# A change to a kernel

A Trainium2 kernel in raw Bass. Each change is traced through the code before it is run; then its result is given, and at the end why.

## The inputs

From the reference program:

~~~python
D_MODEL = 1024
BATCH = 1
SEQ = 512
DEPTH = 2
HEAD_DIM = 64
NSA_HEADS = 16
NSA_GROUPS = 2
NSA_HPG = NSA_HEADS // NSA_GROUPS
NSA_WIDTH = NSA_HEADS * HEAD_DIM
CMP_BLOCK = 32
CMP_STRIDE = 16
CMP_HIDDEN = 2 * HEAD_DIM
SEL_BLOCK = 64
SEL_TOPK = 8
WINDOW = 512
SEL_Q_BLOCK = 64
FOX_HEADS = 16
FOX_WIDTH = FOX_HEADS * HEAD_DIM
Q_BLOCK = 128
ROPE_THETA = 10000.0
RMS_EPS = 1e-6
NEG_INF = -1e30
FORCED_SCORE = 1e4
SPLITS = (
    NSA_WIDTH,
    3 * 2 * NSA_GROUPS * HEAD_DIM,
    3 * NSA_HEADS,
    NSA_WIDTH,
    FOX_WIDTH,
    FOX_WIDTH,
    FOX_WIDTH,
    FOX_HEADS,
    FOX_WIDTH,
    2 * D_MODEL,
)
IN_COLS = sum(SPLITS)
kernel_name = 'nsa_fox_gated_hybrid'
_drawn_inputs = setup_inputs
def setup_inputs(seed: int = 0) -> dict:
    key = jax.random.key(seed)
    ks = jax.random.split(key, 14)
    f32 = jnp.float32
    def nrm(k, shape, scale):
        return jax.random.normal(k, shape, f32) * scale
    return {
        'x': nrm(ks[0], (BATCH, SEQ, D_MODEL), 1.0),
        'norm_g': 1.0 + nrm(ks[1], (DEPTH, D_MODEL), 0.01),
        'w_in': nrm(ks[2], (DEPTH, D_MODEL, IN_COLS), D_MODEL ** -0.5),
        'b_forget': jax.random.uniform(ks[3], (DEPTH, FOX_HEADS), f32, 1.0, 5.0),
        'cmp_pe_k': nrm(ks[4], (DEPTH, CMP_BLOCK, HEAD_DIM), 0.1),
        'cmp_w1_k': nrm(ks[5], (DEPTH, CMP_BLOCK * HEAD_DIM, CMP_HIDDEN), (CMP_BLOCK * HEAD_DIM) ** -0.5),
        'cmp_w2_k': nrm(ks[6], (DEPTH, CMP_HIDDEN, HEAD_DIM), CMP_HIDDEN ** -0.5),
        'cmp_pe_v': nrm(ks[7], (DEPTH, CMP_BLOCK, HEAD_DIM), 0.1),
        'cmp_w1_v': nrm(ks[8], (DEPTH, CMP_BLOCK * HEAD_DIM, CMP_HIDDEN), (CMP_BLOCK * HEAD_DIM) ** -0.5),
        'cmp_w2_v': nrm(ks[9], (DEPTH, CMP_HIDDEN, HEAD_DIM), CMP_HIDDEN ** -0.5),
        'w_proj_nsa': nrm(ks[10], (DEPTH, NSA_WIDTH, D_MODEL), NSA_WIDTH ** -0.5),
        'w_proj_fox': nrm(ks[11], (DEPTH, FOX_WIDTH, D_MODEL), FOX_WIDTH ** -0.5),
        'w_out': nrm(ks[12], (DEPTH, D_MODEL, D_MODEL), D_MODEL ** -0.5),
        'final_g': 1.0 + nrm(ks[13], (D_MODEL,), 0.01),
    }
def setup_inputs(seed=0):
    import zlib
    import numpy as np
    out = dict(_drawn_inputs(seed))
    spreads = {}
    factors = {'norm_g': 8.0,
     'cmp_pe_k': 8.0,
     'cmp_w1_k': 2.826,
     'cmp_w2_k': 2.778,
     'cmp_pe_v': 4.951,
     'final_g': 5.485}
    for name, (base, spread) in spreads.items():
        noise = np.random.default_rng([zlib.crc32(name.encode()), seed]).standard_normal(out[name].shape)
        drawn = base * np.exp(spread * noise) if base else spread * noise
        out[name] = __import__('jax').numpy.asarray(drawn.astype(out[name].dtype))
    for name, factor in factors.items():
        out[name] = (out[name] * factor).astype(out[name].dtype)
    return out
~~~

## The kernel

This version passes the check below. Parts that the changes do not touch are left out, as marked.

~~~python
from contextlib import ExitStack
import numpy as np
import concourse.bass as bass
from concourse import mybir
F32 = mybir.dt.float32
F32R = mybir.dt.float32r
ALU = mybir.AluOpType
ACT = mybir.ActivationFunctionType
AX_X = mybir.AxisListType.X
P = 128
T = 512
D = 1024
DEPTH = 2
HD = 64
HEADS = 16
PAIRS = HEADS // 2
GROUPS = 2
KT = D // P
QT = T // P
CMP_BLOCK, CMP_STRIDE = 32, 16
N_CMP = (T - CMP_BLOCK) // CMP_STRIDE + 1
N_PAD = 32
GF = 4 * HEADS
CJ = CMP_BLOCK // 2
# ... lines 25 to 42 left out
U_CYCLE, U_MERGE, U_OUT, U_ALL = 10, 56, 88, 96
# ... lines 44 to 49 left out
GAINS, PLACES = (DEPTH + 1) * KT, 2 * DEPTH * CJ
# ... lines 51 to 63 left out
    def __init__(self, last=False):
        self.last = last
# ... lines 66 to 82 left out
        self.l, self.i, self.g, self.first, self.last = l, i, g, first, last
# ... lines 84 to 110 left out
def bass_trunk(nc, x, norm_g, w_in, b_forget, pe_k, w1_k, w2_k, pe_v, w1_v, w2_v, w_nsa, w_fox,
               w_out, final_g, rope_c, rope_s, out):
    ctx = ExitStack()
    with ctx:
# ... lines 115 to 121 left out
        u_hi = sb("u_hi", [P, KT, T], F32R)
# ... lines 123 to 131 left out
        ident = sb("ident", [P, P])
# ... lines 133 to 137 left out
        gains = sb("gains", [P, GAINS + PLACES])
        squared = sb("squared", [P, QT])
        rstd_t = sb("rstd_t", [P, QT])
        b_f = sb("b_f", [P, DEPTH])
# ... lines 142 to 170 left out
        with ExitStack() as own_place:
            scope.append(own_place)
            xT = sb("xT", [P, KT, T])
# ... lines 174 to 220 left out
        with ExitStack() as own:
# ... lines 222 to 225 left out
            x_nat = sb("x_nat", [P, QT, D])
            o_nat = sb("o_nat", [P, QT, D])
            o_t = sb("o_t", [P, 2, T])
            gain_rows = sb("gain_rows", [P, P])
            scope.pop()
        c_pe = gains[:, GAINS:GAINS + PLACES].rearrange("p (a l j) -> p a l j", a=2, l=DEPTH)
        gf_raw = o_t[:, 0, :].rearrange("p (k c) -> p k c", k=KT)
        x_dram = nc.dram_tensor("x_scratch", [P, KT, T], F32, kind="Internal").ap()
        f_dram = nc.dram_tensor("f_scratch", [HEADS, 2, T], F32R, kind="Internal").ap()
        acc = [psum(f"acc{n}", [P, T]) for n in range(2)]
        scores = [psum(f"scores{n}", [P, T]) for n in range(2)]
        turned = [psum(f"turned{n}", [P, T]) for n in range(2)]
# ... lines 238 to 243 stand in the diff
        kf_first = sem("kf_first")
        gains_landed = sem("gains_landed")
        places_landed = sem("places_landed")
        places_turned = sem("places_turned")
        places_done = sem("places_done")
        gains_turned = sem("gains_turned")
        gains_done = sem("gains_done")
        x_landed = [sem(f"x_landed{n}") for n in range(4)]
        x_turned = sem("x_turned")
        x_done = sem("x_done")
# ... lines 254 to 260 stand in the diff
        w_hi_done = sem("w_hi_done")
        w_lo_done = sem("w_lo_done")
        unit_mm = sem("unit_mm")
        sq_done = sem("sq_done")
        sq_added = sem("sq_added")
# ... lines 266 to 272 left out
        u_hi_done = sem("u_hi_done")
        u_lo_done = [sem("u_lo_even"), sem("u_lo_odd")]
# ... lines 275 to 286 left out
        c_raw_done = sem("c_raw_done")
# ... lines 288 to 360 left out
        def cycles(eng, l, body, unrolled=False):
# ... lines 362 to 371 left out
            body(Cycle(l, PAIRS - 1, 1, last=True))
# ... lines 373 to 380 left out
        def gain(n, k):
            return gains[:, KT * n + k:KT * n + k + 1]
# ... lines 383 to 386 left out
        def strided(pt, half, first, n):
            ap = pt[:, half, first:first + 384 * n] if first + 384 * n <= PT_COLS else None
            if ap is not None:
# ... lines 390 to 392 left out
        def turned_tiles(s, qt):
            bank = turned[s % 2][:, 0:P * (qt + 1)]
# ... lines 395 to 397 left out
        def _(sp):
            def load(src, l, col, width, half, par, free=None):
                sp.wait_ge(w_lo_done, 2 * half + par + 1 if free is None else free)
                apart(sp)
                sp.dma_start(w_raw[:, par:par + 1, :, 0:width],
                             src[:, bass.ds(l, 1), :, bass.ds(col, width)]).then_inc(w_landed[par], 16)
# ... lines 404 to 411 left out
            for n in range(4):
# ... lines 413 to 415 left out
                sp.dma_start(x_nat[:, :, cols], x[0].rearrange("(i p) d -> p i d", p=P)[:, :, cols]
                             ).then_inc(x_landed[n], 16)
            for l in range(DEPTH):
# ... lines 419 to 445 left out
                half, last = base + U_CYCLE // 2 + 3 * (PAIRS - 1), P * (PAIRS - 1)
                load(w_view, l, C_QB + last, P, half, 0)
                load(w_view, l, C_KB + last, P, half, 1)
                load(w_view, l, C_VB + last, P, half + 1, 0)
                load(w_view, l, C_ZB + last, P, half + 1, 1)
# ... lines 451 to 475 left out
        def _(pool):
            pool.memset(ident[:, :], 0.0).then_inc(consts, 1)
            pool.memset(ones[:, :], 1.0).then_inc(consts, 1)
            pool.wait_ge(consts, 2)
            pool.affine_select(out=ident[:, :], in_=ident[:, :], compare_op=ALU.not_equal, fill=1.0,
# ... lines 481 to 503 left out
            def rotate(l, n, src, to=q_rope):
# ... lines 505 to 510 left out
                pool.tensor_tensor(to[:, :], src[:, :], cosT[:, :], ALU.mult).then_inc(rope_parts, 1)
# ... lines 512 to 554 left out
            def scale_step(pair, s):
# ... lines 556 to 560 left out
                if branch is None:
# ... lines 562 to 566 left out
            def body(cycle):
# ... lines 568 to 576 left out
                at(CYCLE_STEPS + 1 if cycle.last else 16 + LAG_PV + 2, lambda: gate_output(cycle.nsa))
                if cycle.last:
                    at(CYCLE_STEPS + LAG_PV, lambda: gate_output(cycle.fox))
                else:
                    at(plan.end[2] + 4, lambda: q_sin(l * 10 + 3 + i))
                    at(plan.end[2] + 5, lambda: q_sum(l * 10 + 3 + i))
                for s in range(max([plan.slots] + [k + 1 for k in todo])):
                    if s < plan.slots and s - LAG_SCALE < CYCLE_STEPS and cycle.step(s - LAG_SCALE):
                        scale_step(*cycle.step(s - LAG_SCALE))
# ... lines 586 to 591 stand in the diff
                pool.dma_start(x_dram, xT[:, :, :]).then_inc(x_saved, 16)
                pool.wait_ge(x_saved, 16 * (l + 1))
                apart(pool)
                pool.memset(c_blk[:, :, :, :, N_CMP:N_PAD].rearrange("p a j g n -> p (a j g) n"),
                            0.0).then_inc(pads, 1)
# ... lines 597 to 619 left out
                pool.dma_start(xT[:, :, :], x_dram).then_inc(x_back, 16)
        @block.scalar
        def _(act):
            elsewhere = [0]
            def split_hi(half, par, width=P, wait=True):
                act.wait_ge(w_landed[par], 16 * (half + 1 - elsewhere[0]))
                if wait:
                    act.wait_ge(unit_mm, 2 * half + par - 1)
                act.activation(w_hi[:, par, :, 0:width], w_raw[:, par, :, 0:width],
                               ACT.Copy).then_inc(w_hi_done, 1)
            def square(n, k):
                act.wait_ge(x_done, X_DVE + KT * (n - 1) + k + 1)
# ... lines 632 to 639 stand in the diff
                act.wait_ge(var_done, n + 1)
                to = rstd_t if n == 0 else rstd
                act.activation(to[:, :], to[:, :], ACT.Sqrt).then_inc(std_done, 1)
            def swap_copy(c, places=range(4), c_prev=True, src=q_raw):
                if 0 in places:
# ... lines 645 to 647 left out
                for n in places:
                    to = 32 * (n ^ 1)
                    ins = act.activation(q_swap[to:to + 32, :], src[32 * n:32 * n + 32, :], ACT.Copy)
                if 3 in places:
                    ins.then_inc(swap_done, 1)
            def q_round(heads, waits, src=q_rope):
                for s, value in waits:
                    act.wait_ge(s, value)
                for h in heads:
                    ins = act.activation(q_nsa[own(h), h, :], src[own(h), :], ACT.Copy)
                if 1 in heads:
                    ins.then_inc(part_hi_done, 1)
            def qf_round(waits, heads=(0, 1)):
                for s, value in waits:
                    act.wait_ge(s, value)
                for h in heads:
                    ins = act.activation(q_fox[own(h), h, :, :],
                                         qk_raw[own(h), :].unsqueeze(1).broadcast_to([HD, 2, T]), ACT.Copy)
                if 1 in heads:
                    ins.then_inc(part_hi_done, 1)
            def kf_round(waits, heads=(0, 1)):
                for s, value in waits:
                    act.wait_ge(s, value)
                for h in heads:
                    for rows in (own(h), other(h)):
                        ins = act.activation(kf_hi[rows, h, :], qk_raw[own(h), :], ACT.Copy)
# ... lines 674 to 677 left out
            def k_round(src, places, waits):
                for s, value in waits:
                    act.wait_ge(s, value)
                for h, (b, stream) in enumerate(places):
                    for rows in (own(h), other(h)):
                        ins = act.activation(kk_hi[rows, b, stream, :], src[own(h), :], ACT.Copy)
                ins.then_inc(part_hi_done, 1)
            def v_round(n, to):
                act.wait_ge(v_turned, n + 1)
                act.activation(to, misc[:, :].rearrange("p (k s d) -> p s k d", k=QT, s=2),
                               ACT.Copy).then_inc(v_hi_done, 1)
            def z_tanh_of(r, b):
                act.wait_ge(z_raw_done, r + 2)
                act.wait_ge(z_done, r + 1)
                act.activation(z_th[:, :], z_silu[:, b, :], ACT.Tanh, scale=0.5).then_inc(z_th_done, 1)
            def gate_tanh(l, e, par):
                act.wait_ge(m_raw_done, 2 * (KT * l + e) + par + 1)
                act.activation(m_th[:, e % 2, par, :], m_th[:, e % 2, par, :], ACT.Tanh, scale=0.5)\
                    .then_inc(m_th_done, 1)
            def body(cycle):
# ... lines 698 to 701 left out
                for slot, units in plan.begin.items():
                    for u in units:
                        at(slot, lambda u=u: split_hi(*cycle.unit(u + 1)))
                qk = 2 * (l * PAIRS + i)
                if cycle.first or cycle.last:
# ... lines 707 to 710 left out
                if cycle.last:
# ... lines 712 to 716 left out
                if not cycle.last:
# ... lines 718 to 722 left out
                v, z = (2, 3) if cycle.last else (3, 4)
# ... lines 724 to 727 left out
                def exp_step(pair, s):
# ... lines 729 to 731 left out
                    act.activation(prob[:, ring, 0:width], prob[:, ring, 0:width], ACT.Exp,
                                   bias=row_max[:, ring:ring + 1], scale=-1.0,
                                   accum_out=row_sum[:, ring:ring + 1]).then_inc(s_exp, 1)
                def hi_step(pair, s):
# ... lines 736 to 739 left out
                    act.activation(pt_tiles(pt_hi, a, qt), turned_tiles(s, qt), ACT.Copy)\
                        .then_inc(pt_hi_done, 1)
                def lower_half(pair, h):
                    act.wait_ge(pv_mm, pair.a0 + pair.steps // QT // 2 * (h + 1))
                    act.activation(o_low[:, h, :], o_pair[HD:2 * HD, :], ACT.Copy, scale=0.5).then_inc(o_low_done, 1)
# ... lines 745 to 750 left out
                if cycle.last:
# ... lines 752 to 757 left out
                def cmp_exponent():
                    act.wait_ge(cmp_pool, 3 * m + 1)
                    act.activation(pc[:, :, :], pc[:, :, :], ACT.Exp, scale=SCALE).then_inc(cmp_exp, 1)
                def cmp_copy():
                    act.wait_ge(cmp_turned, m + 1)
                    act.activation(pc_t[0:2 * N_PAD, :], misc[0:2 * N_PAD, :], ACT.Copy).then_inc(cmp_pt_hi, 1)
                at(3, cmp_exponent)
                at(6, cmp_copy)
                for s in range(max([plan.slots] + [k + 1 for k in todo])):
                    if s < CYCLE_STEPS:
                        exp_step(*cycle.step(s))
                    if s < plan.slots and s - LAG_TURN < CYCLE_STEPS and cycle.step(s - LAG_TURN):
# ... lines 770 to 801 stand in the diff
                act.activation(gf_w[:, :, 0:GF], gf_raw[:, :, :], ACT.Copy).then_inc(w_hi_done, 2)
                elsewhere[0] += 1
            gf_high(0)
            for n in range(4):
                act.wait_ge(x_landed[n], 16)
            for qt in range(QT - 1):
                act.activation(o_nat[:, qt, :], x_nat[:, qt, :], ACT.Square,
                               accum_out=squared[:, qt:qt + 1]).then_inc(sq_summed, 1)
            for to, src in ((cosT[:, :], rope_c), (sinT[:, :], rope_s)):
                act.dma_start(to, src).then_inc(rope_landed, 16)
# ... lines 812 to 815 left out
            for l in range(DEPTH):
# ... lines 817 to 819 left out
                def compression_source(a):
                    act.wait_ge(c_raw_done, 2 * l + a + 1)
                    for g in range(GROUPS):
                        for par in range(2):
                            src = c_raw[own(g), a, :].rearrange("d (m a) -> d a m", a=2)
                            ins = act.activation(c_src[own(par), a, g, :], src[:, par, :], ACT.Copy)
                    ins.then_inc(c_src_done, 1)
                def compression_tanh(a):
                    act.wait_ge(c_hid_mm, 2 * l + a + 1)
                    act.activation(c_th[:, a, :], turned[a][:, 0:GROUPS * N_PAD], ACT.Tanh, scale=0.5)\
                        .then_inc(c_th_done, 1)
                if l:
                    split_hi(*kv(1))
# ... lines 833 to 835 left out
                split_hi(*kv(4), wait=False)
                act.wait_ge(unit_mm, 2 * half0 + 2)
                split_hi(*kv(5), wait=False)
                act.wait_ge(unit_mm, 2 * half0 + 4)
                act.activation(gf_low[:, :], o_pair[GF:P, :], ACT.Copy).then_inc(gf_low_done, 1)
# ... lines 841 to 843 left out
                act.activation(g_th[:, :], gf[0:3 * HEADS, :], ACT.Tanh, scale=0.5)\
                    .then_inc(g_th_done, 1)
                act.wait_ge(f_step, 6 * l + 2)
                act.activation(f_b[F_ROWS, :], f_b[F_ROWS, :], ACT.Exp, scale=-1.0).then_inc(f_exp, 1)
                split_hi(*kv(6))
# ... lines 849 to 851 left out
                split_hi(*kv(7))
# ... lines 853 to 857 left out
                act.activation(f_hi[F_ROWS, :], f_b[F_ROWS, :], ACT.Copy).then_inc(f_exp, 1)
                compression_tanh(1)
                swap_copy(l * 10 + 2, (0, 1), src=qk_raw)
                split_hi(*kv(8))
                swap_copy(l * 10 + 2, (2, 3), src=qk_raw)
                split_hi(*kv(9))
                k_round(q_rope, [(0, 1), (1, 1)], [(rope_done, l * 10 + 3)])
                split_hi(*kv(10))
# ... lines 866 to 870 left out
                def yt_high(mixer, pieces):
                    for k in pieces:
                        act.activation(yt_hi[mixer][:, k:k + 2, :], y_all[mixer][:, k:k + 2, :],
                                       ACT.Copy).then_inc(yt_hi_done, 1)
                def merged_high(e):
                    act.wait_ge(m_sum_done, KT * l + e + 1)
                    act.activation(m_hi[:, e:e + 1, :], m_sum[:, 0:1, :], ACT.Copy, scale=0.5)\
                        .then_inc(m_hi_done, 1)
                gate_tanh(l, 0, 1)
                split_hi(merge0 + 1, 1)
                act.wait_ge(y_mul, 2 * PAIRS * (l + 1) + 2)
                yt_high(0, (0, 2, 4, 6))
                split_hi(merge0 + 2, 0)
                gate_tanh(l, 1, 0)
                yt_high(1, (0, 2))
                split_hi(merge0 + 2, 1)
                gate_tanh(l, 1, 1)
                yt_high(1, (4, 6))
                split_hi(merge0 + 3, 0)
                merged_high(0)
                for e in range(2, KT):
                    half = merge0 + 2 * e - 1
                    split_hi(half, 1)
                    gate_tanh(l, e, 0)
                    split_hi(half + 1, 0)
                    gate_tanh(l, e, 1)
                    split_hi(half + 1, 1)
                    split_hi(half + 2, 0)
                    merged_high(e - 1)
                split_hi(merge0 + 2 * KT - 1, 1)
                split_hi(merge0 + 2 * KT, 0)
                merged_high(KT - 1)
                out0 = half0 + U_OUT // 2
                def normed(k):
                    square(l + 1, k)
                    if l + 1 < DEPTH:
                        u_high(l + 1, k)
# ... lines 908 to 910 left out
                    act.activation(o_t[:, k % 2, :], xT[:, k, :], ACT.Copy, scale=gain(DEPTH, k)).then_inc(o_t_done, 1)
                def landed_out(k):
                    act.wait_ge(o_turned, k + 1)
                    act.activation(o_nat[:, :, P * k:P * k + P], turned[k % 2][:, :].rearrange("p (q c) -> p q c", q=QT),
                                   ACT.Copy).then_inc(o_copied[k % 2], 1)
                for k in range(KT if l + 1 < DEPTH else KT - 2):
                    split_hi(out0 + (k + 1) // 2, (k + 1) % 2)
# ... lines 918 to 921 left out
                    if l + 1 == DEPTH and k > 2 and k % 2:
                        landed_out(k - 3)
                if l + 1 < DEPTH:
                    normed(KT - 1)
            def last_piece(h, p):
                cols = T_HALF[h]
                act.wait_ge(last_x, 2 * h + p + 1)
                act.wait_ge(sq_added, (KT - 1) * (DEPTH - 1) + KT - 4 + p)
                act.activation(squares[:, p, cols], xT[:, KT - 2 + p, cols], ACT.Square).then_inc(last_sq, 1)
                act.wait_ge(o_turned, KT - 3 + p)
                act.activation(o_t[:, p, cols], xT[:, KT - 2 + p, cols], ACT.Copy, scale=gain(DEPTH, KT - 2 + p)
                               ).then_inc(last_o_t, 1)
            def last_root(h):
                act.wait_ge(var_done, DEPTH + h + 1)
                act.activation(rstd_t[:, 2 * h:2 * h + 2], rstd_t[:, 2 * h:2 * h + 2], ACT.Sqrt).then_inc(std_done, 1)
            def last_scale(h):
                qt, bank = 2 * h + 1, (scores, turned)[h][1]
                act.wait_ge(rstd_t_done, DEPTH + h + 1)
# ... lines 940 to 960 left out
        def _(dve):
# ... lines 962 to 975 left out
            def u_low(n, k, src):
                dve.wait_ge(u_hi_done, KT * n + k + 1)
                dve.scalar_tensor_tensor(u_lo[:, k, :], src, gain(n, k), u_hi[:, k, :],
                                         ALU.mult, ALU.subtract).then_inc(u_lo_done[k % 2], 1)
            def variance(n):
                dve.wait_ge(sq_summed, QT - 1 + n)
                dve.wait_ge(row_squared, 2)
                to, src = (rstd_t, squared) if n == 0 else (rstd, misc)
                dve.tensor_scalar(to[:, :], src[:, :], 1.0 / D, EPS, ALU.mult, ALU.add).then_inc(var_done, 1)
# ... lines 985 to 995 left out
            def raw_of(half, par, c, waits, to=q_raw, bank=None):
# ... lines 997 to 999 left out
                scaled(to[:, :], acc[par][:, :] if bank is None else bank).then_inc(raw_done, 1)
# ... lines 1001 to 1037 left out
            def k_rest(src, places, parts):
                dve.wait_ge(part_hi_done, parts + 1)
                for h, (b, stream) in enumerate(places):
                    for rows in (own(h), other(h)):
                        ins = dve.tensor_tensor(kk_lo[rows, b, stream, :], src[own(h), :],
                                                kk_hi[own(h), b, stream, :], ALU.subtract)
                ins.then_inc(part_lo_done, 1)
            def v_rest(n, to, hi):
                dve.wait_ge(v_hi_done, n + 1)
                dve.tensor_tensor(to, misc[:, :].rearrange("p (k s d) -> p s k d", k=QT, s=2), hi,
# ... lines 1048 to 1052 left out
            def body(cycle):
# ... lines 1054 to 1070 left out
                at(plan.end[0] + (4 if cycle.first or cycle.last else 3), lambda: qf_rest(parts))
                if cycle.last:
# ... lines 1073 to 1076 left out
                if not cycle.last:
# ... lines 1078 to 1081 left out
                v, z = (2, 3) if cycle.last else (3, 4)
# ... lines 1083 to 1090 left out
                if cycle.last:
                    at(plan.end[4] + 1, lambda: gate_of(*cycle.unit(4)[:1], l, 0, 0))
                def max_step(pair, s):
# ... lines 1094 to 1099 left out
                    dve.tensor_tensor_reduce(prob[:, ring, 0:width], scores[s % 2][:, 0:width],
# ... lines 1101 to 1111 left out
                def head_output(pair, h):
                    dve.wait_ge(o_low_done, 2 * pair.r + h + 1)
                    y = y_all[0 if pair.nsa else 1][own(h), bass.ds(pair.i, 1), :]
                    dve.scalar_tensor_tensor(y, o_pair[0:HD, :].unsqueeze(1), 0.5, o_low[:, h:h + 1, :],
# ... lines 1116 to 1122 left out
                if cycle.last:
# ... lines 1124 to 1126 left out
                def cmp_top():
                    dve.wait_ge(cmp_s, m + 1)
                    flat = misc[:, 0:2 * QT * N_PAD].rearrange("p (a n) -> p a n", n=N_PAD)
# ... lines 1130 to 1138 left out
                def cmp_rest():
                    dve.wait_ge(cmp_pt_hi, m + 1)
                    dve.tensor_tensor(pc_t[2 * N_PAD:P, :], misc[0:2 * N_PAD, :], pc_t[0:2 * N_PAD, :],
                                      ALU.subtract).then_inc(cmp_pt_lo, 1)
                cv = o_pair[0:N_PAD, 0:GROUPS * HD].rearrange("n (g d) -> n g d", g=GROUPS)
# ... lines 1144 to 1175 left out
            dve.memset(row_inv[:, 0:1], 0.0).then_inc(w_lo_done, 2)
            dve.memset(row_inv[:, 1:2], 0.0).then_inc(z_done, 1)
            dve.memset(row_sum[:, 1:2], 0.0).then_inc(z_raw_done, 1)
            dve.memset(row_inv[:, 2:3], 0.0).then_inc(y_mul, 2)
            dve.memset(row_inv[:, 3:4], 0.0).then_inc(m_part, 2)
# ... lines 1181 to 1201 stand in the diff
            half0 = 0
            gf_lower()
            for n in range(4):
                dve.wait_ge(x_landed[n], 16)
            dve.tensor_tensor(o_nat[:, QT - 1, :], x_nat[:, QT - 1, :], x_nat[:, QT - 1, :], ALU.mult).then_inc(row_squared, 1)
# ... lines 1207 to 1212 stand in the diff
                    return half0 + n // 2, n % 2
                if l:
                    split_lo(*kv(1))
                    gf_lower()
                variance(l)
# ... lines 1218 to 1220 left out
                def c_raw_of(a):
                    half, par = kv(a)
                    dve.wait_ge(unit_mm, 2 * half + par + 1)
                    scaled(c_raw[:, a, :], acc[par][:, :]).then_inc(c_raw_done, 1)
                def blocks(a):
                    dve.wait_ge(c_src_done, 2 * l + a + 1)
                    dve.wait_ge(places_done, 1)
                    for n in range(CJ // 8):
                        src = c_src[:, a, :, :].rearrange("p g (m r) -> p r g m", r=8)[:, :, :, n:n + N_CMP]
                        pos = c_pe[:, a, l, 8 * n:8 * n + 8].unsqueeze(2).unsqueeze(3)
                        ins = dve.tensor_tensor(c_blk[:, a, 8 * n:8 * n + 8, :, 0:N_CMP], src,
                                                pos.broadcast_to([P, 8, GROUPS, N_CMP]), ALU.add)
                    ins.then_inc(c_blk_done, 1)
                def hidden(a):
                    dve.wait_ge(c_th_done, 2 * l + a + 1)
                    dve.scalar_tensor_tensor(c_hid[:, a, :], c_th[:, a, :], 1.0, turned[a][:, 0:GROUPS * N_PAD],
                                             ALU.add, ALU.mult).then_inc(c_hid_done, 1)
                split_lo(*kv(4))
                if l == 0:
                    dve.wait_ge(rstd_spread, 1)
                    dve.tensor_copy(rstd[:, :], misc[:, :]).then_inc(rstd_done, 1)
# ... lines 1242 to 1246 left out
                dve.tensor_tensor(gf[:, :], o_pair[0:GF, :], gf_low[:, :], ALU.add).then_inc(gf_sum_done, 1)
# ... lines 1248 to 1256 left out
                raw_of(*kv(4), l * 10, [(rope_done, l * 10)] if l else [], bank=scores[0][:, :])
# ... lines 1258 to 1272 left out
                dve.tensor_scalar(gates[:, :, :], misc[:, 0:QT * 3 * HEADS].rearrange("p (q c) -> p q c", q=QT),
# ... lines 1274 to 1290 left out
                ck = scores[0][0:HD, 0:GROUPS * N_PAD].rearrange("d (g n) -> d g n", g=GROUPS)
# ... lines 1292 to 1343 left out
                def residual(k):
                    dve.wait_ge(unit_mm, 2 * half0 + U_OUT + k + 1)
                    dve.tensor_tensor(xT[:, k, :], xT[:, k, :], acc[k % 2][:, :], ALU.add).then_inc(x_done, 1)
                def normed(k):
                    add_squares(l + 1, k)
                    if l + 1 < DEPTH:
                        u_low(l + 1, k, xT[:, k, :])
# ... lines 1351 to 1371 left out
            def last_add(h):
                cols = T_HALF[h]
                dve.wait_ge(last_sq, 2 * h + 1)
                dve.wait_ge(sq_added, (KT - 1) * (DEPTH - 1) + KT - 3)
# ... lines 1376 to 1381 left out
            def last_inverse(h):
                dve.wait_ge(std_done, DEPTH + h + 1)
                dve.reciprocal(rstd_t[:, 2 * h:2 * h + 2], rstd_t[:, 2 * h:2 * h + 2]).then_inc(rstd_t_done, 1)
            def last_scale(h):
                qt, bank = 2 * h, (scores, turned)[h][0]
                dve.wait_ge(rstd_t_done, DEPTH + h + 1)
# ... lines 1388 to 1411 left out
        def _(pe):
            def sum_squares(n):
                pe.wait_ge(sq_added, (KT - 1) * n)
                pe.matmul(misc[:, :], ones[:, :], sq_sum[:, :], start=True, stop=True).then_inc(sq_summed, 1)
# ... lines 1416 to 1420 left out
            def unit_piece(first, last, half, par, width=P, hi=None, lo=None, each_k=None, free=None, bank=None,
                           late_lo=False):
                for n in range(first, last):
# ... lines 1424 to 1430 left out
                    if n == 0:
                        if free is not None:
                            pe.wait_ge(*free)
                    if each_k is not None and which == 0:
                        pe.wait_ge(*each_k(k))
                    w = w_lo if which == 2 else w_hi
                    rhs = (lo if which == 1 else hi)[:, k, :] if hi is not None else \
                        (u_lo if which == 1 else u_hi)[:, k, :]
# ... lines 1439 to 1442 left out
            def bank_read(cycle, u):
# ... lines 1444 to 1451 left out
                if u == 4:
                    return (v_raw_done, l * 10 + 3 + i) if cycle.last else (raw_done, l * 10 + 4 + i)
                return (z_raw_done, r + 3) if cycle.last else (v_raw_done, l * 10 + 3 + i)
            def turn_v(n, src):
                pe.wait_ge(v_raw_done, n + 1)
                for kt in range(QT):
                    ins = pe.transpose(misc[:, P * kt:P * kt + P], src[:, P * kt:P * kt + P], ident[:, :])
                ins.then_inc(v_turned, 1)
            def body(cycle):
# ... lines 1461 to 1465 left out
                extra.setdefault(plan.end[2 if cycle.last else 3] + 2, []).append(turn)
                def score_step(pair, s):
# ... lines 1468 to 1475 left out
                    if not (cycle.first and pair is nsa and s < 2):
                        pe.wait_ge(s_max, pair.s0 + s - 1)
                    to = scores[s % 2][:, 0:n]
# ... lines 1479 to 1482 left out
                def turn_step(pair, s):
                    qt = s % QT
                    pe.wait_ge(s_scaled, pair.s0 + s + 1)
                    if not (cycle.first and pair is nsa and s < 2):
                        pe.wait_ge(pt_lo_done, pair.s0 + s - 1)
                    for kt in range(qt + 1):
                        ins = pe.transpose(turned[s % 2][:, P * kt:P * kt + P],
                                           prob[:, s % SM_RING, P * kt:P * kt + P], ident[:, :])
                    ins.then_inc(s_turned, 1)
                def value_step(pair, a):
                    h, stream, _ = pair.atts()[a]
                    per_head = pair.steps // QT // 2
                    first, last = a % per_head == 0, a % per_head == per_head - 1
# ... lines 1496 to 1498 left out
                    if cycle.first and pair is nsa and a == 0:
# ... lines 1500 to 1502 left out
                    for kt in range(QT):
                        q0 = P * kt
                        v = v_pair[:, pair.g, stream, kt, :] if pair.nsa else v_fox[:, stream, kt, :]
                        for m, pt in enumerate((pt_hi, pt_lo)):
                            ins = pe.matmul(o_pair[:, q0:T], v, pt[:, a % 2, 384 * kt + q0:384 * kt + T],
                                            start=first and (kt, m) == (0, 0),
                                            stop=last and (kt, m) == (QT - 1, 1))
                    ins.then_inc(pv_mm, 1)
                def cmp_scores():
# ... lines 1512 to 1515 left out
                    for qt in range(QT):
                        ins = pe.matmul(misc[:, 64 * qt:64 * qt + 64], q_raw[:, P * qt:P * qt + P],
                                        kcb[:, nsa.g, :], start=True, stop=True)
                    ins.then_inc(cmp_s, 1)
                def cmp_turn():
                    pe.wait_ge(cmp_pool, 3 * nsa.m + 3)
                    apart(pe)
                    for qt in range(QT):
                        ins = pe.transpose(misc[0:2 * N_PAD, P * qt:P * qt + P],
                                           pc[:, 2 * qt:2 * qt + 2, :].rearrange("p h n -> p (h n)"), ident[:, :])
                    ins.then_inc(cmp_turned, 1)
                def cmp_values(h):
                    if h == 0:
                        pe.wait_ge(cmp_pt_lo, nsa.m + 1)
                    pe.matmul(o_pair[:, :], vcb[:, nsa.g, h, :], pc_t[:, :], start=False, stop=False)
# ... lines 1531 to 1553 left out
            def run_in(n):
                for _ in range(n):
                    pe.matmul(x_banks[3][:, 0:P], ones[:, :], ones[:, :], start=True, stop=True)
            pe.wait_ge(consts, 3)
            def first_upper(k):
                pe.wait_ge(w_hi_done, 1)
                pe.wait_ge(u_lo_done[k % 2], k // 2 + 1)
                pe.matmul(acc[0][:, :], w_hi[:, 0, k, :], u_hi[:, k, :], start=(k == 0), stop=False)
                pe.matmul(acc[0][:, :], w_hi[:, 0, k, :], u_lo[:, k, :], start=False, stop=False)
# ... lines 1563 to 1600 stand in the diff
                def hidden(a):
                    pe.wait_ge(c_blk_done, 2 * l + a + 1)
                    for j in range(CJ):
                        ins = pe.matmul(turned[a][:, 0:GROUPS * N_PAD], c_w1[:, a, j, :],
                                        c_blk[:, a, j, :, :].rearrange("p g n -> p (g n)"),
                                        start=(j == 0), stop=(j == CJ - 1))
                    ins.then_inc(c_hid_mm, 1)
                if l:
# ... lines 1609 to 1614 stand in the diff
                    ins = pe.matmul(o_pair[:, :], gf_w[:, k, :], u_lo[:, k, :], start=False, stop=(k == KT - 1))
                ins.then_inc(unit_mm, 2)
                if l == 0:
                    spread_rstd(l)
                kv(4, bank=scores[0])
# ... lines 1620 to 1625 left out
                for i in range(QT):
                    ins = pe.transpose(misc[:, 48 * i:48 * i + 48], g_th[:, P * i:P * i + P],
                                       ident[0:3 * HEADS, 0:3 * HEADS])
# ... lines 1629 to 1635 left out
                pe.matmul(scores[0][0:HD, 0:64], c_w2[:, 0, :], c_hid[:, 0, :], start=True,
                          stop=True).then_inc(c_out_mm, 1)
                pe.wait_ge(c_hid_done, 2 * l + 2)
                for g in range(GROUPS):
                    ins = pe.matmul(o_pair[0:N_PAD, HD * g:HD * g + HD], c_hid[:, 1, N_PAD * g:N_PAD * g + N_PAD],
# ... lines 1641 to 1667 left out
                def turn_out(k):
# ... lines 1669 to 1671 left out
                    for i in range(QT):
                        ins = pe.transpose(turned[k % 2][:, P * i:P * i + P], o_t[:, k % 2, P * i:P * i + P], ident[:, :])
                    ins.then_inc(o_turned, 1)
                for k in range(KT if l + 1 < DEPTH else KT - 2):
                    unit_piece(0, 24, half0 + U_OUT // 2 + k // 2, k % 2, hi=m_hi, lo=m_lo,
                               each_k=(lambda n: (m_lo_done, KT * l + n + 1)) if k == 0 else None,
                               free=(m_part, 2 * KT * (l + 1) + 1 + k) if k < 2 else (x_done, X_DVE + KT * l + k - 1))
                    if l + 1 == DEPTH and k > 1:
                        turn_out(k - 2)
            def last_piece(h, p, first=0, last=24):
                half, cols = half0 + U_OUT // 2 + KT // 2 - 1, T_HALF[h]
                for n in range(first, last):
                    k, which = divmod(n, 3)
                    if n == 0 and h == 0:
                        pe.wait_ge(w_lo_done, 2 * half + p + 3)
                        pe.wait_ge(x_done, X_DVE + KT * (DEPTH - 1) + KT - 3 + p)
# ... lines 1688 to 1693 left out
            def last_sums(h):
                pe.wait_ge(last_added, h + 1)
                pe.wait_ge(var_done, DEPTH + h)
                for qt in (2 * h, 2 * h + 1):
                    pe.matmul(misc[:, qt:qt + 1], sq_sum[:, P * qt:P * qt + P], ones[:, 0:1],
                              start=(qt == 2 * h), stop=False, skip_group_check=True)
                pe.wait_ge(last_sq, 2 * h + 2)
                for qt in (2 * h, 2 * h + 1):
                    ins = pe.matmul(misc[:, qt:qt + 1], squares[:, 1, P * qt:P * qt + P], ones[:, 0:1],
                                    start=False, stop=(qt == 2 * h + 1), skip_group_check=True)
                ins.then_inc(last_summed, 1)
            def last_turns(h):
                pe.wait_ge(last_o_t, 2 * h + 2)
                for n in range(2):
                    qt, bank = 2 * h + n, (scores, turned)[h][n]
                    if h:
                        pe.wait_ge(o_copied[n], KT // 2 - 1)
                    for p in range(2):
                        ins = pe.transpose(bank[:, P * p:P * p + P], o_t[:, p, P * qt:P * qt + P], ident[:, :])
# ... lines 1713 to 1724 left out
_INS = ["x", "norm_g", "w_in", "b_forget", "cmp_pe_k", "cmp_w1_k", "cmp_w2_k", "cmp_pe_v", "cmp_w1_v",
        "cmp_w2_v", "w_proj_nsa", "w_proj_fox", "w_out", "final_g"]
# ... lines 1727 to 1748 left out
~~~

## The check

Each version is built for the chip and then run in the instruction-level simulator with its race detector on. The run must end, and the outputs must be finite and agree with the reference within bounds. A version can fail by a data race, a semaphore race, a deadlock, NaN or inf, wrong values, a read of memory that it has not written, or a refusal by the build. The simulator fills memory that was never written with NaN and refuses most reads of bytes that still belong to an earlier tile.

## Change 1, to the kernel above

~~~diff
--- before.py
+++ after.py
@@ -238,6 +238,7 @@
         o_pair = psum("o_pair", [P, T])
         misc = psum("misc", [P, T])
         x_banks = turned + scores
+        x_places = turned + scores + [o_pair, misc] + turned
         consts = sem("consts")
         consts_dma = sem("consts_dma")
         rope_landed = sem("rope_landed")
@@ -254,7 +255,7 @@
         x_odd = sem("x_odd")
         gf_landed = sem("gf_landed")
         row_squared = sem("row_squared")
-        X_DVE, X_ACT = KT // 2 - 1, KT // 2 + 1
+        X_DVE, X_ACT = KT // 2, KT // 2
         x_saved = sem("x_saved")
         x_back = sem("x_back")
         w_landed = [sem(f"w_landed{n}") for n in range(2)]
@@ -586,6 +587,8 @@
                     for what in todo.get(s, []):
                         what()
             for l in range(DEPTH):
+                if l == 0:
+                    pool.wait_ge(w_landed[0], 32)
                 pool.wait_ge(x_odd, X_ACT)
                 pool.wait_ge(x_done, X_DVE + KT * l)
                 apart(pool)
@@ -632,8 +635,8 @@
                 if k > 1:
                     act.wait_ge(sq_added, (KT - 1) * (n - 1) + k - 1)
                 act.activation(squares[:, k % 2, :], xT[:, k, :], ACT.Square).then_inc(sq_done, 1)
-            def u_high(n, k):
-                act.activation(u_hi[:, k, :], xT[:, k, :], ACT.Copy, scale=gain(n, k)).then_inc(u_hi_done, 1)
+            def u_high(n, k, src=None):
+                act.activation(u_hi[:, k, :], xT[:, k, :] if src is None else src, ACT.Copy, scale=gain(n, k)).then_inc(u_hi_done, 1)
             def table_of_sqrt():
                 act.activation(row_max[:, 0:1], ones[:, 0:1], ACT.Sqrt)
             def root(n):
@@ -770,32 +773,32 @@
                         hi_step(*cycle.step(s - LAG_TURN))
                     for what in todo.get(s, []):
                         what()
-            for n, src in ((0, norm_g[0]), (1, norm_g[1]), (DEPTH, final_g)):
-                act.dma_start(gain_rows[KT * n:KT * n + KT, :], src.rearrange("(k p) -> k p", p=P)
-                              ).then_inc(gains_landed, 16)
+            act.dma_start(gain_rows[0:KT * DEPTH, :], norm_g.rearrange("l (k p) -> (l k) p", p=P)).then_inc(gains_landed, 16)
+            act.dma_start(gain_rows[KT * DEPTH:GAINS, :], final_g.rearrange("(k p) -> k p", p=P)).then_inc(gains_landed, 16)
             for a, pe in ((0, pe_k), (1, pe_v)):
                 first = P - PLACES + a * DEPTH * CJ
                 act.dma_start(gain_rows[first:first + DEPTH * CJ, :], pe.rearrange("l (j a) d -> (l j) (a d)", a=2)
                               ).then_inc(places_landed, 16)
             act.wait_ge(consts, 2)
             table_of_sqrt()
-            for k in range(0, KT, 2):
-                last = k == KT - 2
-                for own_k in (k, k + 1) if last else (k + 1,):
-                    act.wait_ge(x_turned, own_k + 1)
-                    act.activation(xT[:, own_k, :], x_banks[own_k % 4][:, :], ACT.Copy).then_inc(x_odd, 1)
-                if k == 0:
-                    act.wait_ge(gains_done, 1)
-                if last:
-                    act.wait_ge(x_odd, X_ACT - 1)
-                else:
-                    act.wait_ge(x_done, k // 2 + 1)
-                u_high(0, k)
-                act.wait_ge(x_odd, X_ACT if last else k // 2 + 1)
-                u_high(0, k + 1)
-                if k == 0:
-                    split_hi(0, 0, wait=False)
+            def turned_high(k):
+                act.wait_ge(x_turned, k + 1)
+                u_high(0, k, x_places[k][:, :])
+            def turned_x(k):
+                act.wait_ge(u_lo_done[1], k // 2 + 1)
+                act.activation(xT[:, k, :], x_places[k][:, :], ACT.Copy).then_inc(x_odd, 1)
+            act.wait_ge(gains_done, 1)
+            turned_high(0)
+            split_hi(0, 0, wait=False)
+            turned_high(1)
+            turned_high(2)
+            turned_high(3)
+            turned_x(1)
+            for k in range(4, KT):
+                turned_high(k)
             split_hi(0, 1, wait=False)
+            for k in (5, 3, 7):
+                turned_x(k)
             def gf_high(l):
                 act.wait_ge(gf_landed, 32 * (l + 1))
                 act.wait_ge(gf_low_done, l)
@@ -1181,21 +1184,20 @@
             dve.memset(row_sum[:, 0:1], 0.0).then_inc(o_read, 1)
             def turned_x(k):
                 dve.wait_ge(x_turned, k + 1)
-                dve.tensor_copy(xT[:, k, :], x_banks[k % 4][:, :]).then_inc(x_done, 1)
-            turned_x(0)
+                dve.tensor_copy(xT[:, k, :], x_places[k][:, :]).then_inc(x_done, 1)
             dve.wait_ge(gains_turned, 1)
             dve.tensor_copy(gains[:, 0:GAINS], misc[:, 0:GAINS]).then_inc(gains_done, 1)
             dve.wait_ge(gains_done, 1)
-            u_low(0, 0, xT[:, 0, :])
-            u_low(0, 1, xT[:, 1, :])
-            turned_x(2)
+            u_low(0, 0, x_places[0][:, :])
             split_lo(0, 0)
-            turned_x(4)
-            for k in range(2, KT):
-                u_low(0, k, xT[:, k, :])
+            u_low(0, 1, x_places[1][:, :])
+            u_low(0, 2, x_places[2][:, :])
+            turned_x(0)
+            for k in range(3, KT):
+                u_low(0, k, x_places[k][:, :])
             split_lo(0, 1)
-            dve.wait_ge(places_turned, 1)
-            dve.tensor_copy(gains[:, GAINS:GAINS + PLACES], misc[:, GAINS:GAINS + PLACES]).then_inc(places_done, 1)
+            for k in (4, 2, 6):
+                turned_x(k)
             def gf_lower():
                 dve.wait_ge(w_hi_done, 2 * half0 + 4)
                 dve.tensor_tensor(gf_w[:, :, GF:P], gf_raw[:, :, :], gf_w[:, :, 0:GF], ALU.subtract).then_inc(w_lo_done, 2)
@@ -1207,6 +1209,8 @@
             dve.wait_ge(row_squared, 1)
             dve.tensor_reduce(squared[:, QT - 1:QT], o_nat[:, QT - 1:QT, :], AX_X, ALU.add).then_inc(row_squared, 1)
             dve.wait_ge(consts, N_CONSTS)
+            dve.wait_ge(places_turned, 1)
+            dve.tensor_copy(gains[:, GAINS:GAINS + PLACES], misc[:, GAINS:GAINS + PLACES]).then_inc(places_done, 1)
             for l in range(DEPTH):
                 half0 = l * (U_ALL // 2)
                 def kv(n):
@@ -1563,38 +1567,41 @@
             def first_lower(k):
                 pe.wait_ge(w_lo_done, 3)
                 return pe.matmul(acc[0][:, :], w_lo[:, 0, k, :], u_hi[:, k, :], start=False, stop=(k == KT - 1))
+            def turn_x(k):
+                pe.wait_ge(x_landed[k // 2], 16)
+                for i in range(QT):
+                    ins = pe.transpose(x_places[k][:, P * i:P * i + P], x_nat[:, i, P * k:P * k + P], ident[:, :])
+                ins.then_inc(x_turned, 1)
             run_in(8)
-            for k in range(KT):
-                pe.wait_ge(x_landed[k // 2], 16)
-                if k >= 4:
-                    pe.wait_ge(x_odd if k % 2 else x_done, k // 2 - 1)
-                for i in range(QT):
-                    ins = pe.transpose(x_banks[k % 4][:, P * i:P * i + P], x_nat[:, i, P * k:P * k + P], ident[:, :])
-                ins.then_inc(x_turned, 1)
-                if k == 0:
-                    pe.wait_ge(gains_landed, 16 * (DEPTH + 1))
-                    pe.transpose(misc[:, 0:GAINS], gain_rows[0:GAINS, :], ident[0:GAINS, 0:GAINS]
-                                 ).then_inc(gains_turned, 1)
-                if k == 1:
-                    run_in(3)
-                if k == 3:
-                    first_upper(0)
-                    first_upper(1)
-                if k == 5:
-                    first_lower(0)
-                    first_lower(1)
-            for k in range(2, KT):
+            turn_x(0)
+            pe.wait_ge(gains_landed, 32)
+            pe.transpose(misc[:, 0:GAINS], gain_rows[0:GAINS, :], ident[0:GAINS, 0:GAINS]).then_inc(gains_turned, 1)
+            turn_x(1)
+            run_in(3)
+            first_upper(0)
+            turn_x(2)
+            turn_x(3)
+            first_lower(0)
+            first_upper(1)
+            first_lower(1)
+            turn_x(4)
+            pe.wait_ge(gains_done, 1)
+            turn_x(5)
+            first_upper(2)
+            first_lower(2)
+            pe.wait_ge(x_done, 1)
+            turn_x(6)
+            pe.wait_ge(x_odd, 1)
+            turn_x(7)
+            for k in range(3, KT):
                 first_upper(k)
                 ins = first_lower(k)
             ins.then_inc(unit_mm, 1)
             pe.wait_ge(consts, N_CONSTS)
-            pe.wait_ge(places_landed, 32)
-            pe.transpose(misc[:, GAINS:GAINS + PLACES], gain_rows[P - PLACES:P, :], ident[P - PLACES:P, P - PLACES:P]
-                         ).then_inc(places_turned, 1)
             for l in range(DEPTH):
                 half0 = l * (U_ALL // 2)
-                readers = [(x_done, X_DVE + KT * l - 1), (x_done, X_DVE + KT * l), None, None,
-                           None, (c_raw_done, 2 * l + 2), (c_raw_done, 2 * l + 1),
+                readers = [(x_done, X_DVE + KT * l - 1) if l else None, (x_done, X_DVE + KT * l) if l else None, None, None,
+                           None if l else (x_done, X_DVE), (c_raw_done, 2 * l + 2), (c_raw_done, 2 * l + 1),
                            (raw_done, l * 10 + 2), (raw_done, l * 10 + 3), (v_raw_done, l * 10 + 1)]
                 def kv(n, **more):
                     unit_piece(0, 24, half0 + n // 2, n % 2, kv_widths[n], free=readers[n], **more)
@@ -1609,6 +1616,12 @@
                     kv(0, each_k=lambda k: (u_lo_done[k % 2], KT // 2 * l + k // 2 + 1))
                     sum_squares(l)
                 kv(1, late_lo=True)
+                if l == 0:
+                    pe.wait_ge(x_odd, 2)
+                    pe.wait_ge(places_landed, 32)
+                    pe.transpose(misc[:, GAINS:GAINS + PLACES], gain_rows[P - PLACES:P, :],
+                                 ident[P - PLACES:P, P - PLACES:P]).then_inc(places_turned, 1)
+                    pe.wait_ge(x_done, 2)
                 pe.wait_ge(w_lo_done, 2 * half0 + 2 + 4)
                 for k in range(KT):
                     pe.matmul(o_pair[:, :], gf_w[:, k, :], u_hi[:, k, :], start=(k == 0), stop=False)
~~~

### Trace

1. The hunks in order.
 - `x_places` is added: places 0..7 are turned0, turned1, scores0, scores1, o_pair, misc, turned0, turned1.
 - `X_DVE, X_ACT` go from 3, 5 to 4, 4.
 - Pool gains a wait on `w_landed[0]` ≥ 32 before the save of `xT` in layer 0.
 - `u_high` takes an optional source.
 - ACT: three gain DMAs become two. `u_high(0, k)` reads PSUM, and copies to `xT` for k = 1, 5, 3, 7 increment `x_odd`.
 - DVE: `u_low(0, k)` reads PSUM, and copies to `xT` for k = 0, 4, 2, 6 increment `x_done`. The copy of `places` moves behind `gf_lower` and the row square.
 - PE: `turn_x` and a new order of the first unit. `readers[0]`, `[1]` and `[4]` change for l = 0.
 - PE: the places transpose moves behind `kv(1)`, with waits `x_odd` ≥ 2 and `x_done` ≥ 2.

2. Gain DMAs. `norm_g` [2, 1024] as `(l k) p` is 16 rows of 128; l steps 1024 and k steps 128, so l and k merge. They fill rows 0:16; `final_g` fills 16:24, and GAINS = 24. Two DMAs give 32, which PE awaits in full, so no partial count can pass. Closed.

3. First trip through the engines, for a cycle.
 - PE does `turn_x(0)`, the gains transpose, `turn_x(1)`, `run_in(3)`. `first_upper(0)` then needs `w_hi_done` ≥ 1 and `u_lo_done[0]` ≥ 1.
 - DVE copies the gains and sets `gains_done`. ACT then does `turned_high(0)` (`x_turned` ≥ 1) and `split_hi(0, 0, wait=False)`.
 - DVE does `u_low(0, 0)` on `u_hi_done` ≥ 1, then `split_lo(0, 0)`. PE proceeds to `turn_x(2)` and `turn_x(3)`.
 - `first_lower(0)` needs `w_lo_done` ≥ 3: the memset gives 2 and `split_lo` 1. `first_upper(1)` needs `u_lo_done[1]` ≥ 1, from `u_low(0, 1)` after `turned_high(1)`; x tile 1 was turned before `first_upper(0)`.
 No circle so far.

4. Middle trips. `turn_x(4)` has no bank wait; o_pair is unused before it in the printed lines. `turn_x(5)` overwrites misc columns 0:24, where the gains stood; `pe.wait_ge(gains_done, 1)` is in front. `first_upper(2)` needs `u_lo_done[0]` ≥ 2, that is k = 0 and 2; tile 2 is already turned. `turn_x(6)` needs `x_done` ≥ 1, set by DVE `turned_x(0)`, which stands after `u_low(0, 2)` and needs only three `u_hi`. `turn_x(7)` needs `x_odd` ≥ 1, set by ACT `turned_x(1)` after `turned_high(3)`; that waits for `u_lo_done[1]` ≥ 1. All producers precede these waits.

5. Can `turn_x(6)` overwrite turned0 while some reader of tile 0 is still active? Readers are ACT `u_high(0, 0)`, DVE `u_low(0, 0)` and DVE `turned_x(0)`. `u_low` waits on `u_hi_done`, PE has waited on `u_lo_done[0]` ≥ 1 in `first_upper(0)`, and `x_done` ≥ 1 covers the copy. For turned1, `x_odd` ≥ 1 covers the ACT copy, which itself waited for `u_low(0, 1)`. Closed.

6. Do ACT and DVE ever read one bank together? The Trainium skill's PSUM page says that even two reads on one bank and quadrant collide. For tile k: `u_high` first, then `u_low` by `u_hi_done` ≥ k+1. The DVE copies of 0, 4, 2, 6 follow `u_low` on DVE, after that wait. The ACT copies wait `u_lo_done[1]` ≥ k//2+1: 1 for k=1, 3 for k=5, 2 for k=3, 4 for k=7, and the odd tiles 1, 3, 5, 7 count to exactly these values. `run_in` writes scores1, but both printed calls precede `turn_x(3)` on PE. Closed.

7. Last trips. ACT does `turned_high(4..7)`, `split_hi(0, 1)`, then copies 5, 3, 7: `x_odd` ends at 4. DVE does `u_low(3..7)`, `split_lo(0, 1)`, copies 4, 2, 6: `x_done` ends at 4. These equal `X_ACT` and `X_DVE`, so Pool reads a complete `xT`. Later values such as `X_DVE + KT * (n - 1) + k + 1` shift by the constant. PE's accumulation in acc0 starts at k=0 and stops with `first_lower(7)`; other work between lies in other banks.

8. Operands. `u_low` is `scalar_tensor_tensor` with one PSUM tensor, an SBUF scalar and an SBUF tensor, so it keeps to the limit of one PSUM tensor input. ACT reads PSUM with a pointer scale in SBUF; legal. All outputs are SBUF.

9. Reuse of banks after the first unit.
 - acc1 for `kv(1)`: `readers[1]` is None at l = 0, and acc1 has no earlier reader in the printed start. The `if free is not None` guard accepts it.
 - misc: the places transpose waits `x_odd` ≥ 2, and the second `x_odd` is k = 5, the copy that follows `u_low(0, 5)`.
 - o_pair: the gf matmul waits `x_done` ≥ 2; the second is k = 4. Right tile.
 - scores0: `kv(4, bank=scores[0])` waits `x_done` ≥ 4; k = 2 is the third. Covered.
 - turned0 and turned1: `hidden(a)` waits `c_blk_done`, which follows `c_src_done` from ACT, after ACT copy 7, and is on DVE after copy 6. Covered.

10. The moved places copy. Is there a circle? PE's gf matmuls need `w_lo_done` ≥ 6: 2 from the memset, 2 from the two splits, 2 from `gf_lower`. `gf_lower` stands before the DVE wait on `places_turned`. The transpose itself needs `kv(1)`, ACT's copy of 5 and `places_landed`; none needs the DVE copy. `blocks` still waits `places_done`.
 Does PE overwrite misc before DVE reads the places? The next printed writer is `spread_rstd(0)`; its waits are left out, but the root chain begins with `variance(0)` on DVE, behind the copy.
 Could later `gain_rows` use collide with a tile sharing its bytes? Old code also left that transpose unordered with Pool's save and pads, and the DVE writers that start the layer come after the copy. The layout lines are left out.

11. Pool's `w_landed[0]` ≥ 32. It means the second load into parity 0. By `load`, such a load is released by `w_lo_done`; the first split has 3. gf is loaded elsewhere (`gf_landed`), so this is unit 4. Could SP wait for `x_saved` before that load, making a circle? SP's order there is left out; no printed line shows it. As to semaphore order, the parity 0 loads go one after the other, released by the split of the previous, so 32 has one meaning.

12. Layer 1: `readers[0]` is (x_done, 11), the residual of k = 6 in acc0; `[1]` is 12, k = 7 in acc1. Same tiles as before, and `[4]` is None as before.

13. Weighing. The riskiest new access is `turn_x(5)` and then the places transpose in misc, closed by `gains_done` ≥ 1 and by `x_odd` ≥ 2 with the copy order 1, 5, 3, 7. The remaining doubt is the unseen SP order behind the new Pool wait. The forecast is a pass.

Verdict before the run: it passes the check (chance of passing: 85 in 100).

### Result

The version passed the check. It also gave the right result on a Trainium2 chip.

## Why change 1 passed

A near version failed with a data race:

~~~text
PsumBankConflict: PSUM bank conflict (core 0): DVE READ(turned0) and the earlier Activation READ(turned0) both use PSUM bank 4, partitions 0-31, and nothing orders them: the earlier instruction is Activation instruction #6 and engine DVE is only synchronized with Activation instructions through #0.
Prior Instruction I-2249 : ACT Activation wait:S[x_turned]>=1 out=[dt.float32r@u_hi_set:[[4096, 128], [1, 512]]] in=[dt.float32@turned0_set:[[512, 128], [1, 512]], 0, dt.float32@gains_set:[[88, 128], [1, 1]], 0] func=ActivationFunctionType.Copy  update:S[u_hi_done]++1
[cut]
~~~

From that version to this one:

~~~diff
--- before.py
+++ after.py
@@ -1189,8 +1189,10 @@
             dve.tensor_copy(gains[:, 0:GAINS], misc[:, 0:GAINS]).then_inc(gains_done, 1)
             dve.wait_ge(gains_done, 1)
-            turned_x(0)
             u_low(0, 0, x_places[0][:, :])
             split_lo(0, 0)
-            for k in range(1, KT):
+            u_low(0, 1, x_places[1][:, :])
+            u_low(0, 2, x_places[2][:, :])
+            turned_x(0)
+            for k in range(3, KT):
                 u_low(0, k, x_places[k][:, :])
             split_lo(0, 1)
@@ -1580,6 +1582,6 @@
             turn_x(2)
             turn_x(3)
+            first_lower(0)
             first_upper(1)
-            first_lower(0)
             first_lower(1)
             turn_x(4)
~~~

The riskiest place is a PSUM bank that ACT and DVE both read while tile 0 leaves it. ACT's `u_high(0, 0)` now reads `x_places[0]`, which is turned0, and DVE reads the same bank in `u_low` and `turned_x(0)`. The PSUM skill page states that two engines on one bank and quadrant collide, reads against reads included.

In this version `u_low(0, 0, x_places[0][:, :])` comes first on DVE, and its line `dve.wait_ge(u_hi_done, KT * n + k + 1)` waits for `u_hi_done` ≥ 1, the increment of that ACT read. `turned_x(0)` stands behind it on the same queue.

In the near version `turned_x(0)` stood before `u_low(0, 0, ...)`. Its only wait is `x_turned` ≥ 1, which PE raises and which ACT's read waits on too. So the two reads were unordered. The message names that pair: `DVE READ(turned0)` and `Activation READ(turned0)`, the latter with `wait:S[x_turned]>=1` and `update:S[u_hi_done]++1`.

The PE hunk of the near diff only swaps `first_lower(0)` and `first_upper(1)`; the message does not concern it.

The ACT copies are guarded in the other direction by `act.wait_ge(u_lo_done[1], k // 2 + 1)`: thresholds 1, 3, 2, 4 for k = 1, 5, 3, 7.

The trace in hindsight. The forecast was right. Step 6 decided it: it asks whether ACT and DVE read one bank together and closes the DVE copies by "follow `u_low` on DVE, after that wait", the order the near version lacked.

Step 9 holds too. `x_done` counts the copies 0, 4, 2, 6, so the second is k = 4 and the o_pair wait holds; k = 2 is the third, so the wait for `x_done` ≥ 4 covers scores0, and 3 would do. 

Steps 10 and 11 rested on left-out lines: the `spread_rstd` waits, the SBUF layout and SP's load order. The pass settles these for the simulator; the chip run gave the right result.

To carry over. When a change lets a second engine read a PSUM bank directly, check that a semaphore orders every pair of reads of that bank by ACT and DVE, not only writes against reads; a shared wait on the producer orders neither reader against the other.
